# A change to a kernel

A Trainium2 kernel in raw Bass for eight cores. Each change is traced through the code before it is run; then its result is given, and at the end why.

## The inputs

From the reference program:

~~~python
D_MODEL = 1024
BATCH = 32
SEQ = 2048
DEPTH = 1
N_HEADS = 16
N_KV_HEADS = 4
HEAD_DIM = 64
D_ATTN = N_HEADS * HEAD_DIM
D_KV = N_KV_HEADS * HEAD_DIM
WINDOW = 128
BLOCK = 128
KSPAN = BLOCK + 2 * WINDOW
NEG_INF = -1e30
D_CONV = D_MODEL
CONV_WIDTH = 3
N_EXPERTS = 16
CAPACITY_FACTOR = 2
D_FF_EXPERT = 2048
DEEPNORM_ALPHA = (2.0 * DEPTH) ** 0.25
DEEPNORM_BETA = (8.0 * DEPTH) ** -0.25
LN_EPS = 1e-5
IN_SPLITS = (D_ATTN, D_KV, D_KV, D_CONV, D_CONV, D_CONV, D_MODEL, D_MODEL)
D_IN = sum(IN_SPLITS)
SPLIT_IDX = [int(c) for c in np.cumsum(IN_SPLITS)[:-1]]
def setup_inputs(seed: int = 0) -> dict:
    key = jax.random.key(seed)
    ks = jax.random.split(key, 18)
    f32 = jnp.float32
    nrm = lambda k, s: jax.random.normal(k, s, f32)
    L = DEPTH
    col_scale = np.ones((D_IN,), np.float32)
    col_scale[D_ATTN + D_KV:D_ATTN + 2 * D_KV] = DEEPNORM_BETA
    w_in = nrm(ks[3], (L, D_MODEL, D_IN)) * (D_MODEL ** -0.5) * jnp.asarray(col_scale)
    return {
        "x": nrm(ks[0], (BATCH, SEQ, D_MODEL)),
        "ln0_g": 1.0 + 0.02 * nrm(ks[1], (D_MODEL,)),
        "ln0_b": 0.02 * nrm(ks[2], (D_MODEL,)),
        "w_in": w_in,
        "conv_w": nrm(ks[4], (L, CONV_WIDTH, D_CONV)) * (CONV_WIDTH ** -0.5),
        "attn_sink": 0.5 * nrm(ks[5], (L, N_HEADS)),
        "w_attn_o": nrm(ks[6], (L, D_ATTN, D_MODEL)) * (D_ATTN ** -0.5) * DEEPNORM_BETA,
        "w_conv_o": nrm(ks[7], (L, D_CONV, D_MODEL)) * (D_CONV ** -0.5) * DEEPNORM_BETA,
        "w_out": nrm(ks[8], (L, D_MODEL, D_MODEL)) * (D_MODEL ** -0.5) * DEEPNORM_BETA,
        "ln1_g": 1.0 + 0.02 * nrm(ks[9], (L, D_MODEL)),
        "ln1_b": 0.02 * nrm(ks[10], (L, D_MODEL)),
        "w_router": nrm(ks[11], (L, D_MODEL, N_EXPERTS)) * (D_MODEL ** -0.5),
        "w_gate": nrm(ks[12], (L, N_EXPERTS, D_MODEL, D_FF_EXPERT)) * (D_MODEL ** -0.5),
        "w_up": nrm(ks[13], (L, N_EXPERTS, D_MODEL, D_FF_EXPERT)) * (D_MODEL ** -0.5),
        "w_down": nrm(ks[14], (L, N_EXPERTS, D_FF_EXPERT, D_MODEL)) * (D_FF_EXPERT ** -0.5) * DEEPNORM_BETA,
        "ln2_g": 1.0 + 0.02 * nrm(ks[15], (L, D_MODEL)),
        "ln2_b": 0.02 * nrm(ks[16], (L, D_MODEL)),
    }
~~~

## The kernel

This version passes the check below. Parts that the changes do not touch are left out, as marked.

~~~python
import numpy as np
import concourse.bass as bass
import concourse.mybir as mybir
from contextlib import ExitStack
from concourse.bass_utils import run_bass_kernel_spmd
F32 = mybir.dt.float32
BF16 = mybir.dt.bfloat16
I32 = mybir.dt.int32
U32 = mybir.dt.uint32
AF = mybir.ActivationFunctionType
ALU = mybir.AluOpType
D = 1024
SEQ = 2048
NT16 = SEQ // 128
NEXP = 16
CAP = 256
DFF = 2048
ALPHA = 2.0 ** 0.25
EPS = 1e-5
NCORES = 8
WBIG_COLS = 9728
OQ, OKV, OCONV, OE1, OE2, OWO = 0, 1024, 1536, 4608, 6656, 8704
NFS = 7
NZ = 4
HB = [(0, 7), (7, 14), (14, 16)]
def key_blocks(n):
    return [kb for kb in (n - 1, n, n + 1) if 0 <= kb < NT16]
class Program:
    def __init__(self, nseq):
        self.nseq = nseq
        self.steps = []
        self.seen = {}
        self.ordinal = {}
        self.pieces = []
        self.ring = 0
        self.ring_of = {}
        self.ring_user = {}
    def put(self, *st):
        k = st[0]
        self.seen[k] = self.seen.get(k, 0) + 1
        self.ordinal[st] = self.seen[k]
        self.steps.append(st)
        for _ in range({"q": 1, "k": 1, "v": 1, "ga": 2, "cv": 2, "gc": 2, "wo": 2}.get(k, 0)):
            self.ring_user[self.ring] = st
            self.ring_of.setdefault(st, []).append(self.ring)
            self.ring += 1
        if k == "qk":
            for kbi in range(len(key_blocks(st[2]))):
                self.ring_user[self.ring] = st + (kbi,)
                self.ring_of.setdefault(st, []).append(self.ring)
                self.ring += 1
    def at(self, *st):
        return self.ordinal[st]
def order_of_work(nseq):
    P = Program(nseq)
    npiece = nseq * 21
    state = {"issued": 0}
    def want(i):
        while state["issued"] < min(npiece + NEXP * 8 - 4, i + 3):
            P.put("wl", state["issued"])
            state["issued"] += 1
    def ln0_group(s, i):
        if i < NT16:
            P.put("ln0", s, i)
        if 1 <= i <= NT16:
            P.put("x16", s, i - 1)
            P.put("xtr", s, i - 1)
        if i + 2 < NT16 and i >= 1:
            P.put("xl", s, i + 2)
        if 2 <= i <= NT16 + 1:
            P.put("xev", s, i - 2)
    want(0)
    for t in range(3):
        P.put("xl", 0, t)
    for i in range(NT16 + 2):
        ln0_group(0, i)
    for s in range(nseq):
# ... lines 78 to 86 left out
        for t in range(NT16):
            P.put("v", s, t)
        want(p0 + 3)
        late = []
        for n in range(NT16):
            for g in range(4):
                P.put("qk", s, n, g)
                for st in late:
                    P.put(*st)
                late = [("pv", s, n, g)]
                if g == 3:
                    late.append(("on", s, n))
                    late.append(("otr", s, n))
        for st in late:
            P.put(*st)
        for c in range(8):
            want(p0 + 3 + c // 2)
            for tg in range(4):
# ... lines 105 to 120 left out
                P.put("xl", s + 1, t)
        for t in range(3):
            P.put("zl", s, t)
        for i in range(NT16 + 3):
            if i < NT16:
                P.put("wo", s, i)
            if 1 <= i <= NT16:
                P.put("x1b", s, i - 1)
                P.put("x1t", s, i - 1)
            if i + 3 < NT16:
                P.put("zl", s, i + 3)
            if 2 <= i <= NT16 + 1:
                P.put("rt", s, i - 2)
                P.put("sm", s, i - 2)
            if s + 1 < nseq:
                ln0_group(s + 1, i)
    P.put("topk")
    for j in range(2 * nseq):
        P.put("gath", 0, j)
    pi = npiece
    for e in range(NEXP - 1):
        if e + 1 < NEXP:
            for j in range(2 * nseq):
                P.put("gath", e + 1, j)
        P.put("wdl", e)
        for j in range(2 * nseq):
            P.put("xgt", e, j)
        for fg in range(4):
            want(pi)
            want(pi + 1)
            for fc in range(4):
                for so in range(0, 256 * nseq, 512):
                    P.put("gu", e, fg * 4 + fc, so)
            pi += 2
        if e == NEXP - 2:
            for i in range(4):
                P.put("wx", i)
        for j in range(2 * nseq):
            P.put("dn", e, j)
    last = NEXP - 1
    P.put("wdl", last)
    for j in range(2 * nseq):
        P.put("xgt", last, j)
    want(pi)
    want(pi + 1)
    late = []
    def one_fin():
        i = late.pop(0)
        if i % NT16 == 0:
            for m in range(NFS - 2):
                P.put("fl", i + m)
        if i % NT16 + NFS - 2 < NT16:
            P.put("fl", i + NFS - 2)
        P.put("fin", i)
        P.put("fo", i)
    for s in range(nseq):
        for f in range(16):
            P.put("gu", last, f, 256 * s)
            if f == 1 and s > 0:
                P.put("dn", last, 2 * s - 2)
                P.put("dn", last, 2 * s - 1)
            if late and f >= 8 or len(late) > 16 or (late and late[0] % 16 >= 8):
                one_fin()
        late += range(s * NT16, (s + 1) * NT16) if s + 1 < nseq else []
    P.put("dn", last, 2 * nseq - 2)
    P.put("dn", last, 2 * nseq - 1)
    late += range((nseq - 1) * NT16, nseq * NT16)
    while late:
        one_fin()
    return P
def build(nseq):
    NT = nseq * SEQ
    NJ = 2 * nseq
    NR = nseq * 16
    NG = NT // 8 // 128
    SOS = list(range(0, 256 * nseq, 512))
    nc = bass.Bass("TRN2", target_bir_lowering=False)
    P = order_of_work(nseq)
    at = P.at
    NPM = nseq * 21
    def din(name, shape, dt=F32):
        return nc.dram_tensor(name, shape, dt, kind="ExternalInput").ap()
# ... lines 203 to 215 left out
    out_d = nc.dram_tensor("out", [NT, D], F32, kind="ExternalOutput").ap()
    xn_d = nc.dram_tensor("xn_s", [NT, D], F32, kind="Internal").ap()
    x1b_d = nc.dram_tensor("x1b_s", [NT, D], BF16, kind="Internal").ap()
    acc_d = nc.dram_tensor("acc_s", [NT, D], F32, kind="Internal").ap()
    aff_d = nc.dram_tensor("aff_s", [64, SEQ], F32, kind="Internal").ap()
    ctx = ExitStack()
    with ctx:
        def sb(name, shape, dt):
            return ctx.enter_context(nc.sbuf_tensor("s_" + name, shape, dt))
        def sem(name):
            return ctx.enter_context(nc.semaphore(name))
# ... lines 227 to 233 left out
        sm_t = sb("sm", [16, 384], F32)
        gb01 = sb("gb01", [128, 4, D], F32)
        emat_t = sb("emat", [128, 6144], BF16)
        identb = sb("identb", [128, 128], BF16)
# ... lines 238 to 240 left out
        esink = sb("esink", [128, 16], F32)
# ... lines 242 to 244 left out
        mv_t = sb("mv", [128, 8, 2], F32)
        rs_t = sb("rstd", [128, 8, 2], F32)
        den_t = sb("den", [128, 2, 32], F32)
        cst_t = sb("consts", [128, 2], F32)
        ps_t = ctx.enter_context(nc.psum_tensor("p_ps", [128, 8, 512], F32))
# ... lines 250 to 255 left out
        xg = xnT_t[:, :].rearrange("p (a j d) -> p a j d", a=2, j=8)
        xgT = kv_t[:, 0:8192].rearrange("p (c t) -> p c t", c=8)
        hT = bufQ_t[:, :].rearrange("p (c t) -> p c t", c=16)
        wdv = bufY_t[:, :].rearrange("p (c n) -> p c n", c=16)
        gb2 = gb01[:, 0:2, :]
# ... lines 261 to 268 left out
        def Wf(off, n):
            return W_t[:, off:off + n]
        def Wb(off, n):
            return W_t[:, off:off + n].bitcast(BF16)
        def psb(b):
            return ps_t[:, b, :]
        def ps8b(b):
            return ps_t[:, b, :].bitcast(BF16).rearrange("p (c t) -> p c t", c=8)
        def xin(i):
            return Wf((i % 3) * 1024, 1024)
        def xn16(i):
            return bufY_t[:, (i % 2) * 1024:(i % 2 + 1) * 1024]
        def zb(i):
            return Wf(3072 + (i % NZ) * 1024, 1024)
        def x1b(i):
            return bufY_t[:, 2048 + (i % 2) * 1024:2048 + (i % 2 + 1) * 1024]
        def x1T(i):
            o = 4096 + (i % 2) * 2048
            return bufY_t[:, o:o + 2048].bitcast(F32).rearrange("p (c t) -> p c t", c=8)
        def fin(i):
            q = i % NFS
            if q == 0:
                return Wf(3072, 1024)
            if q < 3:
                return gb01[:, 1 + q, :]
            return bufQ_t[:, 8192 + (q - 3) * 2048:8192 + (q - 2) * 2048].bitcast(F32)
        def last_slot(i):
            if i < 2:
                v = xnT_t[:, i * 4096:(i + 1) * 4096]
            elif i == 2:
                v = emat_t[:, 0:4096]
            else:
                v = Wb(5120, 2048)
            return v.rearrange("p (k f) -> p k f", k=8)
        def hlast(s):
            return bufQ_t[:, (s % 2) * 4096:(s % 2 + 1) * 4096].rearrange("p (c t) -> p c t", c=16)
        def ye(i):
            return Wf(1024 + (i % 2) * 1024, 1024)
        ex = sm_t[0:16, 0:128]
        rsm = sm_t[0:16, 128:256]
        affo = sm_t[0:16, 256:384]
        names = {}
        for n in ("pe_xtr pe_q pe_k pe_v pe_qk pe_pv pe_otr pe_ga pe_cv pe_gc pe_wo pe_x1t pe_rt pe_sm pe_tk pe_xgt pe_gu pe_dn "
                  "a_const a_sq0 a_x16 a_xev a_q a_exp a_oev a_ga a_cc a_cy a_gc a_sq1 a_x1b a_x1t a_ex a_val a_xgt a_gu a_dn a_f a_self "
                  "v_mv0 v_ln0 v_k v_v v_em v_on v_ga v_u v_cy v_gc v_z v_mv1 v_ln1 v_sm v_aff v_idf v_idx v_xgt v_gu v_fmv v_fin v_self "
                  "g_const g_rs cst cstw afs tk gb2s wds").split():
            names[n] = sem(n)
        S = names
# ... lines 317 to 324 left out
        scs = [sem("sc%d" % i) for i in range(2)]
        fls = [sem("fl%d" % i) for i in range(NFS)]
        fss = [sem("fs%d" % i) for i in range(NFS)]
        blk0, blk_group = {}, []
        for st in P.steps:
            if st[0] == "qk":
                blk0[st[1:]] = len(blk_group)
                blk_group += [at(*st)] * len(key_blocks(st[2]))
        def freed(r):
            st = P.ring_user[r]
            k = st[0]
            if k == "qk":
                return S["a_exp"], blk0[st[1:4]] + st[4] + 1
            n = at(*st)
            if k in ("ga", "cv", "gc"):
                first = P.ring_of[st][0] == r
                return {"ga": (S["a_ga"], S["v_ga"]), "cv": (S["a_cc"], S["v_u"]), "gc": (S["a_gc"], S["v_gc"])}[k][0 if first else 1], n
            return {"q": S["a_q"], "k": S["v_k"], "v": S["v_v"], "wo": S["v_z"]}[k], n
# ... lines 343 to 358 left out
        def slot(p, n):
            return wsl_t[:, p % 4, 0:8 * n].rearrange("p (k f) -> p k f", k=8)
        def piece_in(p):
            return wls[p % 4], 16 * (p // 4 + 1)
        def group(e, out, pairs):
            n = len(pairs)
            ins = None
            for i, (l, r) in enumerate(pairs):
                ins = e.matmul(out, l, r, start=(i == 0), stop=(i == n - 1))
            return ins
        def pe(e):
            e.wait_ge(S["cst"], 16 * 7)
            e.wait_ge(S["cstw"], 16 * 2)
            for st in P.steps:
# ... lines 373 to 420 left out
                elif k == "pv":
# ... lines 422 to 427 left out
                        if s > 0:
                            e.wait_ge(S["a_x1t"], s * 16)
                            e.wait_ge(S["v_aff"], s * 16)
                    if g == 0 and n > 0:
                        e.wait_ge(S["v_on"], at("on", s, n - 1))
                    for r in range(4):
                        h = 4 * g + r
                        o = (h % 7) * 65
                        ins = group(e, ps_t[:, 4 + h // 7, o:o + 65],
                                    [(Wb(1536 + ((b0 + i) % 6) * 256, 256)[:, r * 128:(r + 1) * 128], vext[:, kb, g, :]) for i, kb in enumerate(kbs)])
                    ins.then_inc(S["pe_pv"], 1)
                elif k == "otr":
                    s, n = st[1:]
                    i = at(*st)
                    e.wait_ge(S["v_on"], i)
                    if n == 0:
                        e.wait_ge(S["a_xev"], (s + 1) * 16)
                    if i > 1:
# ... lines 446 to 464 left out
                elif k == "cv":
# ... lines 466 to 471 left out
                    for m, b in ((0, rr[0] % 4), (1, rr[1] % 4), (2, 4 + i % 3)):
                        if m < 2:
                            e.wait_ge(*freed(rr[m] - 4))
                        else:
                            e.wait_ge(S["v_on"], at("on", s, 15))
                            if i > 3:
                                e.wait_ge(S["v_cy"], i - 3)
                        group(e, psb(b), [(wv[:, q, m * 128:(m + 1) * 128], xnT[:, q, tsl]) for q in range(8)]).then_inc(S["pe_cv"], 1)
# ... lines 480 to 520 left out
                elif k == "xgt":
# ... lines 522 to 526 left out
                        e.wait_ge(S["a_oev"], nseq * 16)
                        e.wait_ge(S["a_val"], 1)
                        e.wait_ge(S["v_idx"], 1)
                    if i > 1:
                        e.wait_ge(S["a_xgt"], i // 2)
                        e.wait_ge(S["v_xgt"], (i - 1) // 2)
                    for c in range(8):
                        ins = e.transpose(ps8b(7)[:, c, :], xg[:, x % 2, j, c * 128:(c + 1) * 128], identb[:, :])
                    ins.then_inc(S["pe_xgt"], 1)
                elif k == "gu":
                    x, f, so = st[1:]
# ... lines 538 to 542 left out
                    e.wait_ge(S["a_xgt"], (x + 1) * NJ // 2)
                    e.wait_ge(S["v_xgt"], (x + 1) * NJ // 2)
                    for m, s_free in ((0, S["a_gu"]), (1, S["v_gu"])):
                        b = 2 * (i % 2) + m
                        if far:
                            w = (f // 4 - 2) * 2 + m
                            wv = last_slot(w)
# ... lines 550 to 552 left out
                            e.wait_ge(*piece_in(p + m))
                        if i > 2:
                            e.wait_ge(s_free, i - 2)
                        if x > 0 and f == 0 and so == 0:
                            e.wait_ge(S["a_dn"], x * NJ)
                        group(e, ps_t[:, b, 0:sn], [(wv[:, q, fc * 128:(fc + 1) * 128], xgT[:, q, so:so + sn]) for q in range(8)]
                              ).then_inc(S["pe_gu"], 1)
                elif k == "dn":
# ... lines 561 to 571 left out
                            e.wait_ge(S["v_xgt"], NEXP * NJ // 2)
                        e.wait_ge(S["v_aff"], nseq * 16)
                        e.wait_ge(S["a_x1t"], nseq * 16)
                    if i > 2:
                        e.wait_ge(S["a_dn"], i - 2)
                    if last:
                        hv = hlast(j // 2)[:, :, (j % 2) * 128:(j % 2) * 128 + 128]
# ... lines 579 to 582 left out
        def act(e):
# ... lines 584 to 586 left out
            for st in P.steps:
# ... lines 588 to 622 left out
                        if m >= 3:
                            e.wait_ge(S["v_em"], m - 2)
                        e.activation(out=Wf((m % 3) * 512, 512), in_=psb(P.ring_of[st][kbi] % 4), func=AF.Exp).then_inc(S["a_exp"], 1)
                elif k == "otr":
                    s, n = st[1:]
                    e.wait_ge(S["pe_otr"], at(*st))
                    if n == 0:
# ... lines 630 to 635 left out
                elif k == "ga" or k == "gc":
                    i = at(*st)
                    s, c, tg = st[1:]
                    e.wait_ge(S["pe_" + k], 2 * i - 1)
                    if c == 0 and tg == 0:
                        if k == "ga":
                            e.wait_ge(S["v_on"], at("on", s, 15))
                        else:
                            e.wait_ge(S["v_cy"], at("cvo", s, 7, 3))
                    if i > 2:
# ... lines 646 to 682 left out
                    if i >= 2:
                        e.wait_ge(S["pe_rt"], i - 1)
                    e.activation(out=x1T(i), in_=ps_t[:, 4:6, :].rearrange("p a (c t) -> p (a c) t", c=4), func=AF.Copy).then_inc(S["a_x1t"], 1)
                elif k == "rt":
                    s, t = st[1:]
                    i = s * 16 + t
                    e.wait_ge(S["pe_rt"], i + 1)
# ... lines 690 to 696 left out
                elif k == "xgt":
                    x, j = st[1:]
                    if j % 2 == 0:
                        e.wait_ge(S["pe_xgt"], at(*st))
                        if j == 0 and x > 0:
                            e.wait_ge(S["pe_gu"], 2 * x * 16 * len(SOS))
                        e.activation(out=xgT[:, :, j * 128:(j + 1) * 128], in_=ps8b(7), func=AF.Copy).then_inc(S["a_xgt"], 1)
                elif k == "gu":
                    x, f, so = st[1:]
                    i = at(*st)
                    sn = 512 if x < NEXP - 1 else 256
                    e.wait_ge(S["pe_gu"], 2 * i - 1)
                    if i > 2:
                        e.wait_ge(S["v_gu"], i - 2)
                    e.activation(out=Wf((i % 2) * 512, 512)[:, 0:sn], in_=ps_t[:, 2 * (i % 2), 0:sn], func=AF.Silu).then_inc(S["a_gu"], 1)
                elif k == "dn":
                    x, j = st[1:]
                    i = at(*st)
# ... lines 715 to 719 left out
                        e.wait_ge(scs[j % 2], 16 * ((i - 1) // 2))
                    e.activation(out=ye(j).rearrange("p (a f) -> p a f", a=2), in_=ps_t[:, b:b + 2, :], func=AF.Identity,
                                 scale=valT[:, half, col:col + 1]).then_inc(S["a_dn"], 1)
                elif k == "fin":
                    i = st[1]
                    f = fin(i)
                    q = i % 8
# ... lines 727 to 736 left out
        def dve(e):
            n_self = [0]
            def chain(ins):
                ins.then_inc(S["v_self"], 1)
                n_self[0] += 1
            def chained():
                e.wait_ge(S["v_self"], n_self[0])
# ... lines 744 to 747 left out
            for st in P.steps:
                k = st[0]
                if k == "ln0":
# ... lines 751 to 756 left out
                    chained()
                    e.bn_aggr(out=mv_t[:, q, :], in_=st_t[:, q, :]).then_inc(S["v_mv0"], 1)
                    e.wait_ge(S["v_mv0"], i + 1)
                    e.scalar_tensor_tensor(out=xt, in0=xt, scalar=mv_t[:, q, 0:1], in1=gb01[:, 0, :], op0=ALU.subtract, op1=ALU.mult)
                    e.wait_ge(S["a_sq0"], i + 1)
                    chain(e.reciprocal(out=rs_t[:, q, 0:1], in_=rs_t[:, q, 0:1]))
                    chained()
                    e.scalar_tensor_tensor(out=xt, in0=xt, scalar=rs_t[:, q, 0:1], in1=gb01[:, 1, :], op0=ALU.mult, op1=ALU.add
                                           ).then_inc(S["v_ln0"], 1)
# ... lines 766 to 770 left out
                    e.tensor_copy(kT[:, j, tg * 512:(tg + 1) * 512], psb(P.ring_of[st][0] % 4)).then_inc(S["v_k"], 1)
# ... lines 772 to 784 left out
                                        in0=Wf((m % 3) * 512, 512).rearrange("p (h t) -> p h t", h=4),
                                        in1=emat[:, kb - n + 1, 4 * g:4 * g + 4, :], op=ALU.mult).then_inc(S["v_em"], 1)
                elif k == "on":
                    s, n = st[1:]
                    i = at(*st)
                    den = den_t[:, n % 2, 0:16]
                    rden = den_t[:, n % 2, 16:32]
                    yat = Wb(3072 + (n % 2) * 512, 512)
                    e.wait_ge(S["pe_pv"], at("pv", s, n, 3))
                    if i > 2:
                        e.wait_ge(S["pe_otr"], i - 2)
                    if n < 2 and s > 0:
                        e.wait_ge(acs[0], 16 * s * 4)
                        e.wait_ge(S["pe_x1t"], s * 16)
                    for b, (h0, h1) in enumerate(HB):
                        ov = ps_t[:, 4 + b, 0:(h1 - h0) * 65].rearrange("p (h e) -> p h e", h=h1 - h0)
                        ins = e.tensor_tensor(out=den[:, h0:h1], in0=ov[:, :, 64], in1=esink[:, h0:h1], op=ALU.add)
                    chain(ins)
                    chained()
                    chain(e.reciprocal(out=rden, in_=den))
                    chained()
                    for b, (h0, h1) in enumerate(HB):
                        nh = h1 - h0
                        ov = ps_t[:, 4 + b, 0:nh * 65].rearrange("p (h e) -> p h e", h=nh)
                        ins = e.tensor_tensor(out=yat[:, h0 * 64:h1 * 64].rearrange("p (h e) -> p h e", h=nh), in0=ov[:, :, 0:64],
                                              in1=rden[:, h0:h1].unsqueeze(2).to_broadcast([128, nh, 64]), op=ALU.mult)
                    ins.then_inc(S["v_on"], 1)
                elif k == "ga":
                    s, c, tg = st[1:]
                    i = at(*st)
# ... lines 815 to 853 left out
                    e.tensor_tensor(out=qs, in0=t2, in1=qs, op=ALU.add).then_inc(S["v_gc"], 1)
                elif k == "wo":
# ... lines 856 to 867 left out
                    chained()
                    e.bn_aggr(out=mv_t[:, q, :], in_=st_t[:, q, :]).then_inc(S["v_mv1"], 1)
                    e.wait_ge(S["v_mv1"], i + 1)
                    e.scalar_tensor_tensor(out=z, in0=z, scalar=mv_t[:, q, 0:1], in1=gb01[:, 2, :], op0=ALU.subtract, op1=ALU.mult)
                    e.wait_ge(S["a_sq1"], i + 1)
                    chain(e.reciprocal(out=rs_t[:, q, 0:1], in_=rs_t[:, q, 0:1]))
                    chained()
                    e.scalar_tensor_tensor(out=z, in0=z, scalar=rs_t[:, q, 0:1], in1=gb01[:, 3, :], op0=ALU.mult, op1=ALU.add
                                           ).then_inc(S["v_ln1"], 1)
# ... lines 877 to 884 left out
                    e.tensor_tensor(out=affo, in0=ex, in1=rsm, op=ALU.mult).then_inc(S["v_aff"], 1)
# ... lines 886 to 901 left out
                    e.tensor_scalar(out=idxf, in0=idxf, scalar1=offs_t[0:NR, 0:1], scalar2=None, op0=ALU.add).then_inc(S["v_idf"], 1)
                    e.wait_ge(S["pe_tk"], 1)
                    e.tensor_copy(idxT[:, :, 0:NR], ps_t[:, 1, 0:128].rearrange("p (a c) -> p a c", a=2)[:, :, 0:NR]).then_inc(S["v_idx"], 1)
# ... lines 905 to 910 left out
                        e.tensor_copy(xgT[:, :, j * 128:(j + 1) * 128], ps8b(7)).then_inc(S["v_xgt"], 1)
                elif k == "gu":
# ... lines 913 to 919 left out
                    if f == 0 and so >= 512 and x == NEXP - 1:
                        e.wait_ge(S["pe_dn"], x * NJ + so // 128 - 2)
                    hv = hT[:, f, so:so + sn] if x < NEXP - 1 else hlast(so // 256)[:, f, :]
                    e.tensor_tensor(out=hv, in0=ps_t[:, 2 * (i % 2) + 1, 0:sn], in1=Wf((i % 2) * 512, 512)[:, 0:sn], op=ALU.mult
                                    ).then_inc(S["v_gu"], 1)
                elif k == "fin":
                    i = st[1]
                    q = i % 8
                    f = fin(i)
# ... lines 929 to 935 left out
                    chained()
                    e.scalar_tensor_tensor(out=mv_t[:, q, 1:2], in0=st_t[:, q, 1:2], scalar=1.0 / D, in1=st_t[:, q, 2:3], op0=ALU.mult,
                                           op1=ALU.subtract).then_inc(S["v_fmv"], 1)
                    chain(e.scalar_tensor_tensor(out=f, in0=f, scalar=mv_t[:, q, 0:1], in1=gb2[:, 0, :], op0=ALU.subtract, op1=ALU.mult))
                    chained()
                    e.wait_ge(S["g_rs"], i + 1)
                    e.scalar_tensor_tensor(out=f, in0=f, scalar=rs_t[:, q, 0:1], in1=gb2[:, 1, :], op0=ALU.mult, op1=ALU.add).then_inc(S["v_fin"], 1)
        def pool(e):
# ... lines 944 to 948 left out
            for st in P.steps:
# ... lines 950 to 1001 left out
                    c0 = 1024 + (i // 2) * 512
                    e.dma_start(out=last_slot(i), in_=(wg_d if i % 2 == 0 else wu_d)[x, :, c0:c0 + 512].rearrange("(k p) f -> p k f", p=128)
                                ).then_inc(wxs[i], 16)
                elif k == "fin":
                    i = st[1]
                    q = i % 8
                    if i == 0:
# ... lines 1009 to 1102 left out
def _alibi_table():
    slopes = (2.0 ** (-8.0 * np.arange(1, 17) / 16)).astype(np.float64)
    j = np.arange(128)[:, None]
    i = np.arange(128)[None, :]
    E = np.zeros((128, 3, 16, 128), np.float32)
    for typ, dist in enumerate((128 + i - j, np.abs(i - j), 128 + j - i)):
        valid = dist <= 128
        for h in range(16):
            E[:, typ, h, :] = np.where(valid, np.exp(-slopes[h] * dist), 0.0)
    return E.reshape(128, -1)
# ... lines 1113 to 1152 left out
_NC_CACHE = {}
def kernel(**inputs):
    x = np.asarray(inputs["x"], np.float32)
    B = x.shape[0]
    nseq = B // NCORES
    sh = _prep_shared(inputs)
    if nseq not in _NC_CACHE:
# ... lines 1160 to 1170 left out
~~~

## The check

Each version is built for the chip and then run in the instruction-level simulator with its race detector on. The run must end, and the outputs must be finite and agree with the reference within bounds. A version can fail by a data race, a semaphore race, a deadlock, NaN or inf, wrong values, a read of memory that it has not written, or a refusal by the build. The simulator fills memory that was never written with NaN and refuses most reads of bytes that still belong to an earlier tile. The race detector takes semaphore waits and drains, with what follows from them, as order. Queue order serves between TensorE's matmuls and transposes, except in the row-tile case below; on another engine it does not order a compute instruction's write after an earlier compute instruction's read, whatever the distance. It also counts as data races, when nothing orders them, two engines on one PSUM bank and 32-partition quadrant, reads included; two matmuls from different row tiles of one tiling mode into one bank and quadrant; and two Pool instructions in which different Q7 cores both read or both write the same 16 partitions, the cores being counted from each operand's start partition. A wait on an engine's compute instruction covers its earlier compute instructions. Most reads of SBUF or PSUM bytes last written under another tensor's name are refused, padding included.

## Change 1, to the kernel above

~~~diff
--- before.py
+++ after.py
@@ -22,7 +22,6 @@
 OQ, OKV, OCONV, OE1, OE2, OWO = 0, 1024, 1536, 4608, 6656, 8704
 NFS = 7
 NZ = 4
-HB = [(0, 7), (7, 14), (14, 16)]
 def key_blocks(n):
     return [kb for kb in (n - 1, n, n + 1) if 0 <= kb < NT16]
 class Program:
@@ -54,12 +53,17 @@
 def order_of_work(nseq):
     P = Program(nseq)
     npiece = nseq * 21
+    NJ = 2 * nseq
     state = {"issued": 0}
     def want(i):
         while state["issued"] < min(npiece + NEXP * 8 - 4, i + 3):
             P.put("wl", state["issued"])
             state["issued"] += 1
     def ln0_group(s, i):
+        if 2 <= i <= NT16 + 1:
+            P.put("xev", s, i - 2)
+        if 1 <= i <= NT16:
+            P.put("ln0b", s, i - 1)
         if i < NT16:
             P.put("ln0", s, i)
         if 1 <= i <= NT16:
@@ -67,8 +71,6 @@
             P.put("xtr", s, i - 1)
         if i + 2 < NT16 and i >= 1:
             P.put("xl", s, i + 2)
-        if 2 <= i <= NT16 + 1:
-            P.put("xev", s, i - 2)
     want(0)
     for t in range(3):
         P.put("xl", 0, t)
@@ -87,18 +89,17 @@
         for t in range(NT16):
             P.put("v", s, t)
         want(p0 + 3)
-        late = []
-        for n in range(NT16):
-            for g in range(4):
-                P.put("qk", s, n, g)
-                for st in late:
-                    P.put(*st)
-                late = [("pv", s, n, g)]
-                if g == 3:
-                    late.append(("on", s, n))
-                    late.append(("otr", s, n))
-        for st in late:
-            P.put(*st)
+        for b in range(4 * NT16 + 4):
+            if b < 4 * NT16:
+                P.put("qk", s, b // 4, b % 4)
+            if 1 <= b <= 4 * NT16:
+                P.put("pv", s, (b - 1) // 4, (b - 1) % 4)
+            if 2 <= b <= 4 * NT16 + 1:
+                P.put("on", s, (b - 2) // 4, (b - 2) % 4)
+            if 3 <= b <= 4 * NT16 + 2 and (b - 3) % 4 == 3:
+                P.put("otr", s, (b - 3) // 4)
+            if 4 <= b <= 4 * NT16 + 3 and (b - 4) % 4 == 3:
+                P.put("oev", s, (b - 4) // 4)
         for c in range(8):
             want(p0 + 3 + c // 2)
             for tg in range(4):
@@ -121,72 +122,82 @@
                 P.put("xl", s + 1, t)
         for t in range(3):
             P.put("zl", s, t)
-        for i in range(NT16 + 3):
+        for i in range(NT16 + 5):
+            if 4 <= i <= NT16 + 3:
+                P.put("ex", s, i - 4)
+            if 1 <= i <= NT16:
+                P.put("ln1b", s, i - 1)
             if i < NT16:
                 P.put("wo", s, i)
+            if 4 <= i <= NT16 + 3:
+                P.put("sm", s, i - 4)
+            if 2 <= i <= NT16 + 1:
+                P.put("x1t", s, i - 2)
+            if 3 <= i <= NT16 + 2:
+                P.put("rt", s, i - 3)
             if 1 <= i <= NT16:
                 P.put("x1b", s, i - 1)
-                P.put("x1t", s, i - 1)
             if i + 3 < NT16:
                 P.put("zl", s, i + 3)
-            if 2 <= i <= NT16 + 1:
-                P.put("rt", s, i - 2)
-                P.put("sm", s, i - 2)
             if s + 1 < nseq:
                 ln0_group(s + 1, i)
     P.put("topk")
-    for j in range(2 * nseq):
+    for j in range(NJ):
         P.put("gath", 0, j)
-    pi = npiece
+    want(npiece + 1)
+    P.put("wdl", 0)
+    for j in range(NJ):
+        P.put("xgt", 0, j)
     for e in range(NEXP - 1):
-        if e + 1 < NEXP:
-            for j in range(2 * nseq):
-                P.put("gath", e + 1, j)
-        P.put("wdl", e)
-        for j in range(2 * nseq):
-            P.put("xgt", e, j)
+        for j in range(NJ):
+            P.put("gath", e + 1, j)
         for fg in range(4):
-            want(pi)
-            want(pi + 1)
+            want(npiece + e * 8 + fg * 2)
+            want(npiece + e * 8 + fg * 2 + 1)
+            if e == NEXP - 2:
+                P.put("wx", fg)
             for fc in range(4):
                 for so in range(0, 256 * nseq, 512):
                     P.put("gu", e, fg * 4 + fc, so)
-            pi += 2
-        if e == NEXP - 2:
-            for i in range(4):
-                P.put("wx", i)
-        for j in range(2 * nseq):
+        want(npiece + e * 8 + 8)
+        want(npiece + e * 8 + 9)
+        for j in range(NJ):
+            for jj in range(0 if j == 0 else j + 1, min(j + 2, NJ)):
+                P.put("xgt", e + 1, jj)
             P.put("dn", e, j)
+        P.put("wdl", e + 1)
     last = NEXP - 1
-    P.put("wdl", last)
-    for j in range(2 * nseq):
-        P.put("xgt", last, j)
-    want(pi)
-    want(pi + 1)
-    late = []
+    ready = []
     def one_fin():
-        i = late.pop(0)
+        i = ready.pop(0)
         if i % NT16 == 0:
-            for m in range(NFS - 2):
+            for m in range(NFS - 3):
                 P.put("fl", i + m)
-        if i % NT16 + NFS - 2 < NT16:
-            P.put("fl", i + NFS - 2)
-        P.put("fin", i)
-        P.put("fo", i)
+        if i % NT16 + NFS - 3 < NT16:
+            P.put("fl", i + NFS - 3)
+        if i >= 2:
+            P.put("fo", i - 2)
+        P.put("fs", i)
+        if i >= 1:
+            P.put("fc", i - 1)
     for s in range(nseq):
         for f in range(16):
             P.put("gu", last, f, 256 * s)
             if f == 1 and s > 0:
                 P.put("dn", last, 2 * s - 2)
                 P.put("dn", last, 2 * s - 1)
-            if late and f >= 8 or len(late) > 16 or (late and late[0] % 16 >= 8):
+            if ready and (f >= 8 or ready[0] % NT16 >= 8):
                 one_fin()
-        late += range(s * NT16, (s + 1) * NT16) if s + 1 < nseq else []
-    P.put("dn", last, 2 * nseq - 2)
-    P.put("dn", last, 2 * nseq - 1)
-    late += range((nseq - 1) * NT16, nseq * NT16)
-    while late:
+        if s + 1 < nseq:
+            ready += range(s * NT16, (s + 1) * NT16)
+    P.put("dn", last, NJ - 2)
+    P.put("dn", last, NJ - 1)
+    ready += range((nseq - 1) * NT16, nseq * NT16)
+    while ready:
         one_fin()
+    P.put("fc", nseq * NT16 - 1)
+    P.put("fo", nseq * NT16 - 2)
+    P.put("fo", nseq * NT16 - 1)
     return P
 def build(nseq):
     NT = nseq * SEQ
@@ -310,7 +321,7 @@
         names = {}
         for n in ("pe_xtr pe_q pe_k pe_v pe_qk pe_pv pe_otr pe_ga pe_cv pe_gc pe_wo pe_x1t pe_rt pe_sm pe_tk pe_xgt pe_gu pe_dn "
                   "a_const a_sq0 a_x16 a_xev a_q a_exp a_oev a_ga a_cc a_cy a_gc a_sq1 a_x1b a_x1t a_ex a_val a_xgt a_gu a_dn a_f a_self "
-                  "v_mv0 v_ln0 v_k v_v v_em v_on v_ga v_u v_cy v_gc v_z v_mv1 v_ln1 v_sm v_aff v_idf v_idx v_xgt v_gu v_fmv v_fin v_self "
+                  "v_mv0 v_c0 v_c1 v_ln0 v_k v_v v_em v_on v_ga v_u v_cy v_gc v_z v_mv1 v_ln1 v_sm v_aff v_idf v_idx v_xgt v_gu v_fmv v_fce v_fin v_self "
                   "g_const g_rs cst cstw afs tk gb2s wds").split():
             names[n] = sem(n)
         S = names
@@ -325,6 +336,8 @@
         scs = [sem("sc%d" % i) for i in range(2)]
         fls = [sem("fl%d" % i) for i in range(NFS)]
         fss = [sem("fs%d" % i) for i in range(NFS)]
+        def pvb(st):
+            return 4 + at("pv", *st[1:]) % 3
         blk0, blk_group = {}, []
         for st in P.steps:
             if st[0] == "qk":
@@ -428,18 +441,16 @@
                         if s > 0:
                             e.wait_ge(S["a_x1t"], s * 16)
                             e.wait_ge(S["v_aff"], s * 16)
-                    if g == 0 and n > 0:
-                        e.wait_ge(S["v_on"], at("on", s, n - 1))
+                    if at(*st) > 3:
+                        e.wait_ge(S["v_on"], at(*st) - 3)
                     for r in range(4):
-                        h = 4 * g + r
-                        o = (h % 7) * 65
-                        ins = group(e, ps_t[:, 4 + h // 7, o:o + 65],
+                        ins = group(e, ps_t[:, pvb(st), r * 65:r * 65 + 65],
                                     [(Wb(1536 + ((b0 + i) % 6) * 256, 256)[:, r * 128:(r + 1) * 128], vext[:, kb, g, :]) for i, kb in enumerate(kbs)])
                     ins.then_inc(S["pe_pv"], 1)
                 elif k == "otr":
                     s, n = st[1:]
                     i = at(*st)
-                    e.wait_ge(S["v_on"], i)
+                    e.wait_ge(S["v_on"], 4 * i)
                     if n == 0:
                         e.wait_ge(S["a_xev"], (s + 1) * 16)
                     if i > 1:
@@ -473,7 +484,7 @@
                         if m < 2:
                             e.wait_ge(*freed(rr[m] - 4))
                         else:
-                            e.wait_ge(S["v_on"], at("on", s, 15))
+                            e.wait_ge(S["v_on"], at("on", s, 15, 3))
                             if i > 3:
                                 e.wait_ge(S["v_cy"], i - 3)
                         group(e, psb(b), [(wv[:, q, m * 128:(m + 1) * 128], xnT[:, q, tsl]) for q in range(8)]).then_inc(S["pe_cv"], 1)
@@ -527,11 +538,15 @@
                         e.wait_ge(S["a_oev"], nseq * 16)
                         e.wait_ge(S["a_val"], 1)
                         e.wait_ge(S["v_idx"], 1)
-                    if i > 1:
+                        e.wait_ge(S["v_aff"], nseq * 16)
+                    if x > 0 and j == 0:
+                        e.wait_ge(S["pe_gu"], 2 * x * 16 * len(SOS))
+                    if i > 2 and j % 2 == 0:
                         e.wait_ge(S["a_xgt"], i // 2)
-                        e.wait_ge(S["v_xgt"], (i - 1) // 2)
+                    if i > 2 and j % 2 == 1:
+                        e.wait_ge(S["v_xgt"], i // 2 - 1)
                     for c in range(8):
-                        ins = e.transpose(ps8b(7)[:, c, :], xg[:, x % 2, j, c * 128:(c + 1) * 128], identb[:, :])
+                        ins = e.transpose(ps8b(6 + j % 2)[:, c, :], xg[:, x % 2, j, c * 128:(c + 1) * 128], identb[:, :])
                     ins.then_inc(S["pe_xgt"], 1)
                 elif k == "gu":
                     x, f, so = st[1:]
@@ -543,7 +558,7 @@
                     e.wait_ge(S["a_xgt"], (x + 1) * NJ // 2)
                     e.wait_ge(S["v_xgt"], (x + 1) * NJ // 2)
                     for m, s_free in ((0, S["a_gu"]), (1, S["v_gu"])):
-                        b = 2 * (i % 2) + m
+                        b = 2 * ((i - 1) % 2) + m
                         if far:
                             w = (f // 4 - 2) * 2 + m
                             wv = last_slot(w)
@@ -553,7 +568,7 @@
                             e.wait_ge(*piece_in(p + m))
                         if i > 2:
                             e.wait_ge(s_free, i - 2)
-                        if x > 0 and f == 0 and so == 0:
+                        if i == x * 16 * len(SOS) + 2 and x > 0:
                             e.wait_ge(S["a_dn"], x * NJ)
                         group(e, ps_t[:, b, 0:sn], [(wv[:, q, fc * 128:(fc + 1) * 128], xgT[:, q, so:so + sn]) for q in range(8)]
                               ).then_inc(S["pe_gu"], 1)
@@ -572,7 +587,7 @@
                             e.wait_ge(S["v_xgt"], NEXP * NJ // 2)
                         e.wait_ge(S["v_aff"], nseq * 16)
                         e.wait_ge(S["a_x1t"], nseq * 16)
-                    if i > 2:
+                    if j >= 2:
                         e.wait_ge(S["a_dn"], i - 2)
                     if last:
                         hv = hlast(j // 2)[:, :, (j % 2) * 128:(j % 2) * 128 + 128]
@@ -623,7 +638,7 @@
                         if m >= 3:
                             e.wait_ge(S["v_em"], m - 2)
                         e.activation(out=Wf((m % 3) * 512, 512), in_=psb(P.ring_of[st][kbi] % 4), func=AF.Exp).then_inc(S["a_exp"], 1)
-                elif k == "otr":
+                elif k == "oev":
                     s, n = st[1:]
                     e.wait_ge(S["pe_otr"], at(*st))
                     if n == 0:
@@ -639,7 +654,7 @@
                     e.wait_ge(S["pe_" + k], 2 * i - 1)
                     if c == 0 and tg == 0:
                         if k == "ga":
-                            e.wait_ge(S["v_on"], at("on", s, 15))
+                            e.wait_ge(S["v_on"], at("on", s, 15, 3))
                         else:
                             e.wait_ge(S["v_cy"], at("cvo", s, 7, 3))
                     if i > 2:
@@ -683,7 +698,7 @@
                     if i >= 2:
                         e.wait_ge(S["pe_rt"], i - 1)
                     e.activation(out=x1T(i), in_=ps_t[:, 4:6, :].rearrange("p a (c t) -> p (a c) t", c=4), func=AF.Copy).then_inc(S["a_x1t"], 1)
-                elif k == "rt":
+                elif k == "ex":
                     s, t = st[1:]
                     i = s * 16 + t
                     e.wait_ge(S["pe_rt"], i + 1)
@@ -700,7 +715,7 @@
                         e.wait_ge(S["pe_xgt"], at(*st))
                         if j == 0 and x > 0:
                             e.wait_ge(S["pe_gu"], 2 * x * 16 * len(SOS))
-                        e.activation(out=xgT[:, :, j * 128:(j + 1) * 128], in_=ps8b(7), func=AF.Copy).then_inc(S["a_xgt"], 1)
+                        e.activation(out=xgT[:, :, j * 128:(j + 1) * 128], in_=ps8b(6), func=AF.Copy).then_inc(S["a_xgt"], 1)
                 elif k == "gu":
                     x, f, so = st[1:]
                     i = at(*st)
@@ -708,7 +723,7 @@
                     e.wait_ge(S["pe_gu"], 2 * i - 1)
                     if i > 2:
                         e.wait_ge(S["v_gu"], i - 2)
-                    e.activation(out=Wf((i % 2) * 512, 512)[:, 0:sn], in_=ps_t[:, 2 * (i % 2), 0:sn], func=AF.Silu).then_inc(S["a_gu"], 1)
+                    e.activation(out=Wf((i % 2) * 512, 512)[:, 0:sn], in_=ps_t[:, 2 * ((i - 1) % 2), 0:sn], func=AF.Silu).then_inc(S["a_gu"], 1)
                 elif k == "dn":
                     x, j = st[1:]
                     i = at(*st)
@@ -720,7 +735,7 @@
                         e.wait_ge(scs[j % 2], 16 * ((i - 1) // 2))
                     e.activation(out=ye(j).rearrange("p (a f) -> p a f", a=2), in_=ps_t[:, b:b + 2, :], func=AF.Identity,
                                  scale=valT[:, half, col:col + 1]).then_inc(S["a_dn"], 1)
-                elif k == "fin":
+                elif k == "fs":
                     i = st[1]
                     f = fin(i)
                     q = i % 8
@@ -757,8 +772,14 @@
                     chained()
                     e.bn_aggr(out=mv_t[:, q, :], in_=st_t[:, q, :]).then_inc(S["v_mv0"], 1)
                     e.wait_ge(S["v_mv0"], i + 1)
-                    e.scalar_tensor_tensor(out=xt, in0=xt, scalar=mv_t[:, q, 0:1], in1=gb01[:, 0, :], op0=ALU.subtract, op1=ALU.mult)
+                    e.scalar_tensor_tensor(out=xt, in0=xt, scalar=mv_t[:, q, 0:1], in1=gb01[:, 0, :], op0=ALU.subtract, op1=ALU.mult
+                                           ).then_inc(S["v_c0"], 1)
+                elif k == "ln0b":
+                    i = at(*st) - 1
+                    q = i % 4
+                    xt = xin(i)
                     e.wait_ge(S["a_sq0"], i + 1)
+                    e.wait_ge(S["v_c0"], i + 1)
                     chain(e.reciprocal(out=rs_t[:, q, 0:1], in_=rs_t[:, q, 0:1]))
                     chained()
                     e.scalar_tensor_tensor(out=xt, in0=xt, scalar=rs_t[:, q, 0:1], in1=gb01[:, 1, :], op0=ALU.mult, op1=ALU.add
@@ -785,30 +806,24 @@
                                         in0=Wf((m % 3) * 512, 512).rearrange("p (h t) -> p h t", h=4),
                                         in1=emat[:, kb - n + 1, 4 * g:4 * g + 4, :], op=ALU.mult).then_inc(S["v_em"], 1)
                 elif k == "on":
-                    s, n = st[1:]
-                    i = at(*st)
-                    den = den_t[:, n % 2, 0:16]
-                    rden = den_t[:, n % 2, 16:32]
-                    yat = Wb(3072 + (n % 2) * 512, 512)
-                    e.wait_ge(S["pe_pv"], at("pv", s, n, 3))
-                    if i > 2:
-                        e.wait_ge(S["pe_otr"], i - 2)
+                    s, n, g = st[1:]
+                    i = at(*st)
+                    den = den_t[:, i % 2, 0:4]
+                    rden = den_t[:, i % 2, 16:20]
+                    yat = Wb(3072 + (n % 2) * 512, 512)[:, g * 256:(g + 1) * 256]
+                    ov = ps_t[:, pvb(st), 0:260].rearrange("p (h e) -> p h e", h=4)
+                    e.wait_ge(S["pe_pv"], at("pv", s, n, g))
+                    if i > 8:
+                        e.wait_ge(S["pe_otr"], (i - 1) // 4 - 1)
                     if n < 2 and s > 0:
                         e.wait_ge(acs[0], 16 * s * 4)
                         e.wait_ge(S["pe_x1t"], s * 16)
-                    for b, (h0, h1) in enumerate(HB):
-                        ov = ps_t[:, 4 + b, 0:(h1 - h0) * 65].rearrange("p (h e) -> p h e", h=h1 - h0)
-                        ins = e.tensor_tensor(out=den[:, h0:h1], in0=ov[:, :, 64], in1=esink[:, h0:h1], op=ALU.add)
-                    chain(ins)
+                    chain(e.tensor_tensor(out=den, in0=ov[:, :, 64], in1=esink[:, 4 * g:4 * g + 4], op=ALU.add))
                     chained()
                     chain(e.reciprocal(out=rden, in_=den))
                     chained()
-                    for b, (h0, h1) in enumerate(HB):
-                        nh = h1 - h0
-                        ov = ps_t[:, 4 + b, 0:nh * 65].rearrange("p (h e) -> p h e", h=nh)
-                        ins = e.tensor_tensor(out=yat[:, h0 * 64:h1 * 64].rearrange("p (h e) -> p h e", h=nh), in0=ov[:, :, 0:64],
-                                              in1=rden[:, h0:h1].unsqueeze(2).to_broadcast([128, nh, 64]), op=ALU.mult)
-                    ins.then_inc(S["v_on"], 1)
+                    e.tensor_tensor(out=yat.rearrange("p (h e) -> p h e", h=4), in0=ov[:, :, 0:64],
+                                    in1=rden.unsqueeze(2).to_broadcast([128, 4, 64]), op=ALU.mult).then_inc(S["v_on"], 1)
                 elif k == "ga":
                     s, c, tg = st[1:]
                     i = at(*st)
@@ -868,8 +883,15 @@
                     chained()
                     e.bn_aggr(out=mv_t[:, q, :], in_=st_t[:, q, :]).then_inc(S["v_mv1"], 1)
                     e.wait_ge(S["v_mv1"], i + 1)
-                    e.scalar_tensor_tensor(out=z, in0=z, scalar=mv_t[:, q, 0:1], in1=gb01[:, 2, :], op0=ALU.subtract, op1=ALU.mult)
+                    e.scalar_tensor_tensor(out=z, in0=z, scalar=mv_t[:, q, 0:1], in1=gb01[:, 2, :], op0=ALU.subtract, op1=ALU.mult
+                                           ).then_inc(S["v_c1"], 1)
+                elif k == "ln1b":
+                    s, t = st[1:]
+                    i = s * 16 + t
+                    q = 4 + i % 4
+                    z = zb(i)
                     e.wait_ge(S["a_sq1"], i + 1)
+                    e.wait_ge(S["v_c1"], i + 1)
                     chain(e.reciprocal(out=rs_t[:, q, 0:1], in_=rs_t[:, q, 0:1]))
                     chained()
                     e.scalar_tensor_tensor(out=z, in0=z, scalar=rs_t[:, q, 0:1], in1=gb01[:, 3, :], op0=ALU.mult, op1=ALU.add
@@ -920,9 +942,9 @@
                     if f == 0 and so >= 512 and x == NEXP - 1:
                         e.wait_ge(S["pe_dn"], x * NJ + so // 128 - 2)
                     hv = hT[:, f, so:so + sn] if x < NEXP - 1 else hlast(so // 256)[:, f, :]
-                    e.tensor_tensor(out=hv, in0=ps_t[:, 2 * (i % 2) + 1, 0:sn], in1=Wf((i % 2) * 512, 512)[:, 0:sn], op=ALU.mult
+                    e.tensor_tensor(out=hv, in0=ps_t[:, 2 * ((i - 1) % 2) + 1, 0:sn], in1=Wf((i % 2) * 512, 512)[:, 0:sn], op=ALU.mult
                                     ).then_inc(S["v_gu"], 1)
-                elif k == "fin":
+                elif k == "fs":
                     i = st[1]
                     q = i % 8
                     f = fin(i)
@@ -936,8 +958,13 @@
                     chained()
                     e.scalar_tensor_tensor(out=mv_t[:, q, 1:2], in0=st_t[:, q, 1:2], scalar=1.0 / D, in1=st_t[:, q, 2:3], op0=ALU.mult,
                                            op1=ALU.subtract).then_inc(S["v_fmv"], 1)
-                    chain(e.scalar_tensor_tensor(out=f, in0=f, scalar=mv_t[:, q, 0:1], in1=gb2[:, 0, :], op0=ALU.subtract, op1=ALU.mult))
-                    chained()
+                    e.scalar_tensor_tensor(out=f, in0=f, scalar=mv_t[:, q, 0:1], in1=gb2[:, 0, :], op0=ALU.subtract, op1=ALU.mult
+                                           ).then_inc(S["v_fce"], 1)
+                elif k == "fc":
+                    i = st[1]
+                    q = i % 8
+                    f = fin(i)
+                    e.wait_ge(S["v_fce"], i + 1)
                     e.wait_ge(S["g_rs"], i + 1)
                     e.scalar_tensor_tensor(out=f, in0=f, scalar=rs_t[:, q, 0:1], in1=gb2[:, 1, :], op0=ALU.mult, op1=ALU.add).then_inc(S["v_fin"], 1)
         def pool(e):
@@ -1002,7 +1029,7 @@
                     c0 = 1024 + (i // 2) * 512
                     e.dma_start(out=last_slot(i), in_=(wg_d if i % 2 == 0 else wu_d)[x, :, c0:c0 + 512].rearrange("(k p) f -> p k f", p=128)
                                 ).then_inc(wxs[i], 16)
-                elif k == "fin":
+                elif k == "fs":
                     i = st[1]
                     q = i % 8
                     if i == 0:
~~~

### Trace

1. The diff, in its order.
- `HB` goes; three heads-per-bank groups become one bank per four heads.
- `ln0_group`: `xev` moves to the front, and new step `ln0b` runs one group after `ln0`.
- Attention: `on` becomes per group (s, n, g), lags two blocks; `otr` lags three, new `oev` four.
- Post-attention loop: new steps `ex` and `ln1b`, lags of `x1t`, `rt`, `sm` grow, range is NT16+5.
- Experts: `xgt(e+1)` goes between the `dn(e)` steps, `wx` moves before the gu groups, `wdl` follows `dn`.
- Final phase: `fin` splits into `fs` and `fc`, `fo` lags two, `fl` runs four ahead.
- New semaphores `v_c0`, `v_c1`, `v_fce`; `pvb` gives banks 4 to 6.
- PE waits change for pv, otr, cv, xgt, gu, dn; xgt banks become 6 and 7; gu bank parity flips.
- ACT, DVE and Pool branches are renamed to match.

2. Pipeline of `on`. `pv` ordinal i uses bank `4 + i % 3` and waits `v_on >= i - 3` once i > 3. Ordinal 4 uses bank 5, as ordinal 1 did, and waits for 1. Ordinal 65 (s=1) uses bank 6, as ordinal 62 did, and waits for 62. `on` has the same ordinal and reads `ps_t[:, pvb(st), 0:260]`, inside a 512-column bank. Four groups share a bank, and each `start` clears that bank's bits. The groups run one after another, none left open, so no partial sum is lost; the Trainium skill's PSUM page states that hazard only for groups open at once. For s > 0, the printed `a_x1t` and `v_aff` waits cover earlier users of banks 4 to 6.

3. Can `rden` be overwritten while still read? `on(i)` uses `den_t[:, i % 2, ...]` and its last multiply is not chained. `on(i+1)` does `chain(add)` and `chained()`, and that wait covers the earlier multiply of i. Only then can `on(i+2)` rewrite that half.

4. `yat`. It is 1024 bf16 columns, and `(g+1)*256` reaches 1024 at g=3. The slot of n is rewritten from i = 4n+1. At i=9 the wait is `pe_otr >= 8//4 - 1 = 1`, which is otr of n=0, the same slot. At i=65 it is 15, the otr of n=14 of s=0, again the right slot. PE's otr waits `v_on >= 4*i`, all four groups. No hole here.

5. Attention loop ends and deadlock. b runs 0 to 67. `on` ends at b=65, `otr` n=15 at b=66, `oev` n=15 at b=67. `pv(b-1)` needs `on(b-4)`, queued two iterations earlier; `otr` needs `on(b-3)`, queued one earlier; `oev` needs `otr` of the iteration before. Every awaited step precedes its waiter, so these waits form no cycle. The printed `at("on", s, 15)` uses became `(s, 15, 3)`. A raw count of `v_on` in an unprinted line cannot be checked.

6. `ln0b`. Group i issues `ln0b(i-1)`, `ln0(i)`, `x16(i-1)`, `xl(i+2)`. `ln0b` waits `a_sq0` and `v_c0` at i+1, so the in-place centering has landed before scaling. Slot `xin(i+2)` equals `xin(i-1)`, whose `ln0b` and `x16` come first in the program. `mv_t` and `rs_t` use four slots at a lag of one; `v_mv0` covers earlier DVE reads before ACT rewrites `rs_t`. `xev(i-2)` waits for `xtr(i-2)` of the previous group. That closes.

7. Post-attention loop, middle trip i=8: `ex(4)`, `ln1b(7)`, `wo(8)`, `sm(4)`, `x1t(6)`, `rt(5)`, `x1b(7)`, `zl(11)`. PE still alternates rt(4), sm(4), rt(5), so the router bank is reused in the old order. ACT's `x1T(6)` waits `pe_rt >= 5`, which is rt(4), queued in trip 7. `x1b(7)` follows `ln1b(7)` in the same trip. `zb(11)` shares slot 3 with `zb(7)`, whose scaling and `x1b` come earlier in the program. `ln1b` waits `a_sq1` and `v_c1`. The last `ex` and `sm` are at i=19, inside the range of 21. Unprinted store waits are not guessed at.

8. xgt banks. nseq is 4, NJ is 8. xgt j=0, 2, 4, 6 use bank 6, evacuated by ACT; odd j use bank 7, by DVE. i=3 (j=2) waits `a_xgt >= 1`; i=4 waits `v_xgt >= 1`; i=9 waits `a_xgt >= 4`; i=10 waits `v_xgt >= 4`. All match the previous user. The new `v_aff` wait clears bank 6 of the router work.

9. Does `xgT` get overwritten while gu(e) reads it? PE's first xgt of x waits `pe_gu >= 64x`, all gu of earlier experts (32 gu of two increments). DVE needs the transpose first, so it inherits this; ACT also waits it at j=0. The interleave: j=0 issues xgt 0, 1; j=1 issues 2; j=6 issues 7; j=7 none. Eight in all, in ordinal order.

10. gu parity. PE writes `2*((i-1)%2)+m`, ACT reads `2*((i-1)%2)` and DVE reads that plus one: consistent. Each expert starts at odd i, so its first gu is in banks 0 and 1 and its second in 2 and 3. Only the second waits `a_dn >= x*NJ`. The assignment of `b` in dn is left out; the old first gu, in banks 2 and 3, carried that wait, consistent with dn banks beginning at 2. Is hT safe without the wait on the first gu? ACT's Silu waits for that gu's `pe_gu`, DVE multiplies that result, and the increment stands behind all dn matmuls of the previous expert; matmuls complete in program order, as the Trainium skill's TensorE page says. So the old hT reads are over.

11. dn's `j >= 2` wait. For j=0, 1 an earlier dn in the bank, if there is one, belongs to a previous expert. PE already waited `a_dn >= x*NJ` at the second gu, before any dn of x. For the last expert that is i=482, ahead of its first dn. Its printed `v_xgt` wait and gu's `a_xgt` wait clear banks 7 and 6.

12. Weights. At expert end, `want(+9)` issues through piece +11, whose slots belong to +4 to +7, used by already queued gu groups. For e=14 it issues the capped last pieces, through npiece+123. `wdl(e+1)` stands after dn(e). `wx` 0 and 1 cover `xg` half 0, expert 14's rows; its xgt were queued during expert 13's dn, before `wx`. The wait lines are left out.

13. Final phase. `one_fin(i)` issues `fl(i+4)`, `fo(i-2)`, `fs(i)`, `fc(i-1)`. Slot (i+4)%7 was used by i-3, whose `fo` is queued in `one_fin(i-1)`. At i=16, loads 16 to 20 reuse slots of 9 to 13, and fo(13) is already queued. `fc` waits `v_fce` and `g_rs`; centering precedes scaling. Statistics have eight slots. The tail issues fc 63, fo 62, fo 63, and fo 61 comes with i=63. Nothing is skipped.

14. Weighing. No printed line yields a fault. The riskiest new access is the first gu of an expert starting before all of the previous expert's dn results are read; the parity flip to banks 0 and 1, with the second gu's `a_dn` wait, closes it on the inferred dn banks. Residual risk lies in unprinted waits tied to moved steps, a bank conflict being the likeliest form. The forecast is that it passes.

Verdict before the run: it passes the check (chance of passing: 79 in 100).

### Result

The version passed the check. It also gave the right result on a Trainium2 chip.

## Why change 1 passed

A near version failed with a data race:

~~~text
PsumBankConflict: PSUM bank conflict (core 0): Activation READ(p_ps) and the earlier PE WRITE(p_ps) both use PSUM bank 2, partitions 0-31, and nothing orders them: the earlier instruction is PE instruction #28345 and engine Activation is only synchronized with PE instructions through #28324.
Prior Instruction I-36066 :  PE Matmult out=[dt.float32@p_ps_set+1024:[[4096, 128], [1, 256]]] in=[dt.bfloat16@s_kv_set+4096:[[8256, 128], [1, 256]], dt.bfloat16@s_wsl_set+2176:[[16384, 128], [1, 128]]] start_tensor_calc=False stop_tensor_calc=False tile_size=(128, 128) tile_position=(0, 0) 
[cut]
~~~

From that version to this one:

~~~diff
--- before.py
+++ after.py
@@ -569,5 +569,5 @@
                         if i > 2:
                             e.wait_ge(s_free, i - 2)
-                        if x > 0 and f == 0 and b >= 2:
+                        if i == x * 16 * len(SOS) + 2 and x > 0:
                             e.wait_ge(S["a_dn"], x * NJ)
                         group(e, ps_t[:, b, 0:sn], [(wv[:, q, fc * 128:(fc + 1) * 128], xgT[:, q, so:so + sn]) for q in range(8)]
~~~

The easiest place to break is the first use of banks 2 and 3 by an expert's gate and up matmuls, while ACT may still be reading the previous expert's down-projection there. PE now writes `b = 2 * ((i - 1) % 2) + m`, so an expert's first gu is in banks 0 and 1 and its second in banks 2 and 3. The line `if i == x * 16 * len(SOS) + 2 and x > 0:` puts the `a_dn` wait on that second gu whatever its loop indices.

The near version asked for `f == 0 and b >= 2`. For experts 1 to 14 the second gu has f = 0 and so = 512, so it waited. The last expert runs f inside s: ordinal 481 is f = 0 in banks 0 and 1, and 482 is f = 1 in bank 2. Its later f = 0 steps also have odd ordinals, so it never waited.

The message fits: 256 columns belong to the last expert, offset 2176 is f = 1 with contraction chunk 4, and bank 2 is m = 0. Counting 16 matmuls of ordinal 481 and five of 482 from #28324 gives #28345. The ACT partner is not printed in full, but #28324 stands directly before ordinal 481, and the last PE step queued there is `dn` 7 of expert 14. ACT had waited for that dn and nothing later, so its read of bank 2 is the evacuation of that dn, which `a_dn` counts. That two engines on one bank and quadrant need an order is stated by the check, the message and the Trainium skill's PSUM page.

The trace in hindsight. The forecast was right. Step 10 decided it, with step 11 placing the last expert's wait at i=482, the very gu at which the near version failed. Step 10 rested on a guess that dn starts at bank 2, since the assignment of `b` in dn is left out; the message supports ACT reading bank 2 there. Step 8's router bank, step 12's `wdl` and `wx` waits and step 7's store waits rested on left-out lines; the simulator's pass closes them for the simulated run, and the chip result was reported separately as right. Step 10 did not point out that the last expert's second gu has f = 1, which is why the ordinal form matters.

To carry over. When a PSUM bank rotation is shifted and its guard moves to a later step, check the guard's condition under every loop nesting that issues that step, including a last iteration whose loops are swapped.
